# A change to a kernel

A Trainium2 kernel in raw Bass. Each change is traced through the code before it is run; then its result is given, and at the end why.

## The inputs

From the reference program:

~~~python
D_MODEL = 1024
BATCH = 1
SEQ = 512
DEPTH = 1
DEC_BATCH = 1
DEC_SEQ = 512
PAST_LEN = 128
GRID_W = 64
N_MIXERS = 3
EPS = 1e-6
NA_HEADS = 16
NA_HEAD_DIM = D_MODEL // NA_HEADS
NA_MAX_KH = 8
NA_KW = 16
POOL_WINDOWS = (2, 4, 8, 16)
POOL_GROUPS = 4
POOL_GROUP_DIM = D_MODEL // POOL_GROUPS
GLA_HEADS = 4
GLA_DK = D_MODEL // 2
GLA_DV = D_MODEL
GLA_HEAD_K = GLA_DK // GLA_HEADS
GLA_HEAD_V = GLA_DV // GLA_HEADS
GLA_GATE_RANK = 16
GLA_GATE_TAU = 16.0
GLA_CHUNK = 64
GLA_IN_WIDTH = 2 * GLA_DK + 2 * GLA_DV + 2 * GLA_GATE_RANK
N_EXPERTS = 16
EC_CAPACITY = 2
D_EXPERT = 2048
kernel_name = 'hybrid_bidir_encoder_na_pool_gla_ec'
_drawn_inputs = setup_inputs
def setup_inputs(seed: int = 0) -> dict:
    key = jax.random.key(seed)
    ks = jax.random.split(key, 24)
    n_a, n_b, n_c = _mixer_counts()
    nrm = jax.random.normal
    f32 = jnp.float32
    return {
        'x_prompt': nrm(ks[0], (BATCH, SEQ, D_MODEL), f32),
        'x_sample': nrm(ks[1], (DEC_BATCH, DEC_SEQ, D_MODEL), f32),
        'norm_mix_g': 1.0 + 0.02 * nrm(ks[2], (DEPTH, D_MODEL), f32),
        'norm_ffn_g': 1.0 + 0.02 * nrm(ks[3], (DEPTH, D_MODEL), f32),
        'final_norm_g': 1.0 + 0.02 * nrm(ks[4], (D_MODEL,), f32),
        'na_w_qkv': nrm(ks[5], (n_a, D_MODEL, 3 * D_MODEL), f32) * D_MODEL ** -0.5,
        'na_rpb': 0.02 * nrm(ks[6], (n_a, NA_HEADS, 2 * NA_MAX_KH - 1, 2 * NA_KW - 1), f32),
        'na_w_o': nrm(ks[7], (n_a, D_MODEL, D_MODEL), f32) * D_MODEL ** -0.5,
        'pool_w': nrm(ks[8], (n_b, POOL_GROUPS, POOL_GROUP_DIM, POOL_GROUP_DIM), f32) * POOL_GROUP_DIM ** -0.5,
        'pool_scale': 1.0 + 0.02 * nrm(ks[9], (n_b, D_MODEL), f32),
        'gla_w_in': nrm(ks[10], (n_c, D_MODEL, GLA_IN_WIDTH), f32) * D_MODEL ** -0.5,
        'gla_w_gate_f': nrm(ks[11], (n_c, GLA_GATE_RANK, GLA_DK), f32) * GLA_GATE_RANK ** -0.5,
        'gla_b_gate_f': 0.1 * nrm(ks[12], (n_c, GLA_DK), f32),
        'gla_w_gate_b': nrm(ks[13], (n_c, GLA_GATE_RANK, GLA_DK), f32) * GLA_GATE_RANK ** -0.5,
        'gla_b_gate_b': 0.1 * nrm(ks[14], (n_c, GLA_DK), f32),
        'gla_norm_g': 1.0 + 0.02 * nrm(ks[15], (n_c, GLA_DV), f32),
        'gla_w_o': nrm(ks[16], (n_c, GLA_DV, D_MODEL), f32) * GLA_DV ** -0.5,
        'router_w': nrm(ks[17], (DEPTH, D_MODEL, N_EXPERTS), f32) * D_MODEL ** -0.5,
        'moe_w_gate': nrm(ks[18], (DEPTH, N_EXPERTS, D_MODEL, D_EXPERT), f32) * D_MODEL ** -0.5,
        'moe_w_up': nrm(ks[19], (DEPTH, N_EXPERTS, D_MODEL, D_EXPERT), f32) * D_MODEL ** -0.5,
        'moe_w_down': nrm(ks[20], (DEPTH, N_EXPERTS, D_EXPERT, D_MODEL), f32) * D_EXPERT ** -0.5,
    }
def setup_inputs(seed=0):
    import zlib
    import numpy as np
    out = dict(_drawn_inputs(seed))
    spreads = {}
    factors = {'norm_mix_g': 5.91, 'norm_ffn_g': 3.479, 'final_norm_g': 2.87, 'na_rpb': 7.863}
    for name, (base, spread) in spreads.items():
        noise = np.random.default_rng([zlib.crc32(name.encode()), seed]).standard_normal(out[name].shape)
        drawn = base * np.exp(spread * noise) if base else spread * noise
        out[name] = __import__('jax').numpy.asarray(drawn.astype(out[name].dtype))
    for name, factor in factors.items():
        out[name] = (out[name] * factor).astype(out[name].dtype)
    return out
~~~

## The kernel

This version passes the check below. Parts that the changes do not touch are left out, as marked.

~~~python
import numpy as np
import concourse.bass as bass
from concourse import mybir
from contextlib import ExitStack
F32 = mybir.dt.float32
F32R = mybir.dt.float32r
U32 = mybir.dt.uint32
ALU = mybir.AluOpType
ACT = mybir.ActivationFunctionType
AX = mybir.AxisListType
P = 128
D = 1024
T = 512
TRUNKS = 2
# ... lines 15 to 18 left out
HEADS = 16
HD = D // HEADS
E = 16
CAP = 2 * T // E
# ... lines 23 to 28 left out
WIN = 2 * P
WIN_COL = [min(max(QCOLS * i - KW // 2, 0), GRID_W - WIN // ROWS) for i in range(TILES)]
KIND = [0, 1, 1, 2]
PAIRED = 2
HALF_TILES = TILES // 2
# ... lines 34 to 36 left out
GC = GROUP * HD
RAW_SLOTS = 8
SLOTS = 4
PAIR = 2048
# ... lines 41 to 48 left out
O_JOBS = [(f"o{n}", b) for n, b in enumerate((5, 0, 1, 5, 0, 1, 5, 0))]
QK_JOBS = [("q0", 5), ("k0", 0), ("q1", 1), ("k1", 5)]
V_JOBS = [("v0", 0), ("v1", 1), ("v2", 0), ("v3", 1)]
STAGES = {
    "pre": QK_JOBS,
    "first": [*V_JOBS, *QK_JOBS],
    "second": [*W_JOBS, *QK_JOBS],
    "third": [*V_JOBS, *W_JOBS_THIRD, *QK_JOBS],
    "last": [*W_JOBS, *O_JOBS],
}
GROUP_STAGES = ("first", "second", "third", "last")
PAIRS = [("q", 0), ("k", 0), ("v", 0), ("v", 1), ("q", 1), ("k", 1), ("w", 0), ("q", 2), ("k", 2), ("v", 2), ("v", 3),
         ("w", 1), ("q", 3), ("k", 3), ("w", 2), ("w", 3)]
FRONT_PAIRS = TRUNKS * len(PAIRS)
ROUTER_BANKS = (2, 6)
SPLIT_ORDER = [*range(KC // 2, KC), *range(KC // 2)]
PIECES = 2 * TILES
IDLE_BANK = 2
Q_PARTS = 4
K_PARTS = 2
RSTD_BANKS = (6, 6)
FIRST_K_BANK = 4
K_BANK = 5
PAIR_BANKS = (6, 2)
def stage_name(g):
    return GROUP_STAGES[g]
def pair_number(b, what, g):
    if g >= GROUPS:
        b, g = b + 1, g - GROUPS
    return len(PAIRS) * b + PAIRS.index((what, g))
def slot_of(what, g):
    return PAIRS.index((what, g)) % SLOTS
def b_last(b, kind):
    return b + 1 < TRUNKS or kind != "last"
def jobs_before(b, g, bank):
    counts = [sum(k == bank for _, k in STAGES[n]) for n in ("pre", *GROUP_STAGES)]
    return b * sum(counts) + (0 if g is None else sum(counts[:g + 1]))
def turn(b, g, job):
    jobs = STAGES["pre" if g is None else stage_name(g)]
    at = [n for n, _ in jobs].index(job)
    bank = jobs[at][1]
    return bank, jobs_before(b, g, bank) + sum(k == bank for _, k in jobs[:at])
AHEAD = 3
FIN_TILES = TRUNKS * TILES
FIN_SQUARE = 1
WHOLE_PAIRS = (14, 15)
HT_AFTER = 6
QUARTER = 32
QUARTERS = P // QUARTER
PART_AT = P
LISTS = 2 * TRUNKS * E
PICK_STEPS = 3 * (CAP // 8) - 1
SCALED_TILES = (FIN_TILES - 2, FIN_TILES - 1)
SQUARE_ORDER = (0, *range(FIN_SQUARE + 1, TILES), *SCALED_TILES, *range(TILES, SCALED_TILES[0]))
LAST_BEST = (2 + PICK_STEPS + 2 + 4) + 2 + PICK_STEPS - 1
EARLY_BANK = 1
THIRD_SLOTS = (2, 3)
THIRD_KC = 4
FIRST_SPLIT = 4
# ... lines 108 to 113 stand in the diff
def encoder_kernel(nc, x, x_t, g_mix, g_ffn_col, g_ffn, g_fin, w_qkv, bias, w_o, router_w, w_gate, w_up, w_down, identity, y):
    h_dram = nc.dram_tensor("h_rows", [TRUNKS * T, D], F32).ap()
    u_dram = nc.dram_tensor("u_rows", [TRUNKS * T, D], F32).ap()
    wqkv_v = w_qkv.rearrange("(k p) n -> p k n", p=P)
    wo_v = w_o.rearrange("(k p) n -> p k n", p=P)
    with ExitStack() as ctx:
        def sb(name, shape, dt=F32):
            return ctx.enter_context(nc.sbuf_tensor(name, shape, dt))
        def sem(name):
            return ctx.enter_context(nc.semaphore(name))
        ident = sb("ident", [P, P])
        rw = sb("rw", [P, KC, QUARTER])
        adder = sb("adder", [P, E])
        aff = sb("aff", [P, TILES, 2, TRUNKS * E])
        lg = sb("lg", [P, TILES, E])
        g_col = sb("g_col", [P, KC])
        gf_col = sb("gf_col", [P, KC])
        ssq = sb("ssq", [P, 28 + PIECES])
        var = sb("var", [P, 28])
        sdev = sb("sdev", [P, 28])
        rstd = sb("rstd", [P, 28])
        newt = sb("newt", [P, 3, 28])
        mx = sb("mx", [P, 2, TILES])
        nmx = sb("nmx", [P, 2, TILES])
        psum_row = sb("psum_row", [P, 2, TILES])
        rinv = sb("rinv", [P, 2, TILES])
        lstat = sb("lstat", [P, TRUNKS, 3, TILES])
        with ExitStack() as attended:
            piece = attended.enter_context(nc.sbuf_tensor("piece", [P, D // 2], F32))
        topv = sb("topv", [LISTS, CAP])
        topi = sb("topi", [LISTS, CAP], U32)
        topt_all = sb("topt", [P, 3, CAP], U32)
        gv_all = sb("gv", [P, 2, CAP])
        gi = sb("gi", [LISTS, 2, CAP])
        topt, gv = topt_all[0:LISTS, :, :], gv_all[0:LISTS, :, :]
        pick = topt_all[:, :, 0:TRUNKS * E].bitcast(F32)
        lows = topt_all[:, 0:2, TRUNKS * E:CAP].bitcast(F32)
        part_lg = gv_all[:, :, :].rearrange("p a s -> p (a s)")
        gate_w = sb("gate_w", [P, E])
        rows = sb("rows", [P, E], U32)
        first_rows_at = sb("first_rows_at", [CAP, 1], U32)
        def sb_line(name, shape, dt=F32):
            return ctx.enter_context(nc.sbuf_tensor(name, shape, dt, align_bytes=LINE))
        with ExitStack() as front:
            ut_high = front.enter_context(nc.sbuf_tensor("ut_high", [P, KC * T], F32R, align_bytes=LINE))
            ut_rest = front.enter_context(nc.sbuf_tensor("ut_rest", [P, KC * T], F32R, align_bytes=LINE))
        xt_high, xt_rest = sb_line("xt_high", [P, D], F32R), sb_line("xt_rest", [P, D], F32R)
        ht_high, ht_rest = sb_line("ht_high", [P, D], F32R), sb_line("ht_rest", [P, D], F32R)
        raw_more = sb_line("raw_more", [P, 2, PAIR])
        raw = sb_line("raw", [P, SLOTS, PAIR])
        with ExitStack() as shares:
            third = shares.enter_context(nc.sbuf_tensor("third", [P, 2 * SLOTS, PAIR], F32, align_bytes=LINE))
        w_high = sb_line("w_high", [P, SLOTS, PAIR], F32R)
        w_rest = sb_line("w_rest", [P, SLOTS, PAIR], F32R)
        xh = sb_line("xh", [P, TILES, D])
        arena = sb_line("arena", [P, TILES, D])
        early = sb_line("early", [P, TILES * D])
        v_all = sb_line("v", [P, SHARED, TILES, GC])
        v = v_all[:, 0, :, :]
        grow = sb_line("grow", [P, D])
        with ExitStack() as attention:
            bias_sb = attention.enter_context(nc.sbuf_tensor("bias_sb", [P, 2, 3, WIN], F32, align_bytes=LINE))
# ... lines 176 to 185 left out
        bias_of = (bias_sb, early[:, 4 * T:4 * T + PAIRED * 3 * WIN].rearrange("p (a c k) -> p a c k", a=PAIRED, c=3))
# ... lines 187 to 190 left out
        lists_at = 4 * T + PAIRED * 3 * WIN
# ... lines 192 to 208 left out
        ps = ctx.enter_context(nc.psum_tensor("ps", [P, 8 * BANK], F32))
        def bank(b, n=1):
            return ps[:, b * BANK:(b + n) * BANK]
# ... lines 212 to 222 left out
        bias_in = [sem(f"bias_in{s}") for s in range(2)]
        xe_in = [sem(f"xe_in{i}") for i in range(TILES)]
        next_xt_in = [sem(f"next_xt_in{n}") for n in range(2)]
        piece_in, piece_done = sem("piece_in"), sem("piece_done")
        xh_in = sem("xh_in")
        grow_in = sem("grow_in")
        full = {k: sem(f"full{k}") for k in (0, 1, 5)}
        free = {k: sem(f"free{k}") for k in (0, 1, 5)}
        raw_in = [sem(f"raw_in{j}") for j in range(RAW_SLOTS)]
        voff_in = sem("voff_in")
        h_out = sem("h_out")
        u_out = sem("u_out")
        gathered = sem("gathered")
        scattered = sem("scattered")
        ys_free = sem("ys_free")
        h_in = [sem(f"h_in{n}") for n in range(FIN_TILES // 2)]
        whole_done = sem("whole_done")
        y_out = sem("y_out")
        high_done = sem("high_done")
        rest_done = sem("rest_done")
        rest_half = sem("rest_half")
        zeros_done = sem("zeros_done")
        pair_used = sem("pair_used")
        ssq_xa, ssq_xd = sem("ssq_xa"), sem("ssq_xd")
        ssq_f = sem("ssq_f")
        rstd_x = sem("rstd_x")
        rstd_f = sem("rstd_f")
        ssq_h = sem("ssq_h")
        rstd_done = sem("rstd_done")
        var_done = sem("var_done")
        sdev_done = sem("sdev_done")
        norm_step = sem("norm_step")
        scaled = sem("scaled")
        rows_scaled = sem("rows_scaled")
        uth_done = sem("uth_done")
        utr_done = sem("utr_done")
        s_mm = sem("s_mm")
        max_done = sem("max_done")
        nmx_done = sem("nmx_done")
        exp_done = sem("exp_done")
        pt_mm = sem("pt_mm")
        pt_act, pt_dve = sem("pt_act"), sem("pt_dve")
        pv_mm = sem("pv_mm")
        rinv_done = sem("rinv_done")
        norm_done = sem("norm_done")
        ot_done = sem("ot_done")
        oth_done = sem("oth_done")
        rt_mm = sem("rt_mm")
        rt_act, rt_dve = sem("rt_act"), sem("rt_dve")
        rt_used = sem("rt_used")
        part_mm, part_done = sem("part_mm"), sem("part_done")
        rw_done = sem("rw_done")
        lg_step = sem("lg_step")
        lexp_done = sem("lexp_done")
        aff_done = sem("aff_done")
        afft_mm = sem("afft_mm")
        top_step = sem("top_step")
        top_done = sem("top_done")
        route_mm = sem("route_mm")
        route_done = sem("route_done")
        first_done = sem("first_done")
        gate_done = sem("gate_done")
        early_in = sem("early_in")
        early_scaled = sem("early_scaled")
        early_mm = sem("early_mm")
        early_xt_done = sem("early_xt_done")
        early_done = sem("early_done")
        early_silu = sem("early_silu")
        first_half = sem("first_half")
        home_in = [sem(f"home_in{i}") for i in range(SLOTS)]
        third_in = [sem(f"third_in{m}") for m in range(2)]
        third_early, third_used = sem("third_early"), sem("third_used")
        third_silu_done, third_hid_done = sem("third_silu_done"), sem("third_hid_done")
        half_silu, half_hid = sem("half_silu"), sem("half_hid")
        first_xt_done = sem("first_xt_done")
        xt_mm, xth_done, xtr_done = sem("xt_mm"), sem("xth_done"), sem("xtr_done")
        silu_done, hid_done = sem("silu_done"), sem("hid_done")
        ht_mm, hth_done, htr_done = sem("ht_mm"), sem("hth_done"), sem("htr_done")
        last_in = sem("last_in")
        y_last = sem("y_last")
        ssq_d = sem("ssq_d")
        ssq_l = sem("ssq_l")
        rstd_l = sem("rstd_l")
        last_done = sem("last_done")
        h_done = sem("h_done")
        first_half_down = sem("first_half_down")
        last_step = sem("last_step")
        g_copied = sem("g_copied")
        weighted = sem("weighted")
        fin_act = sem("fin_act")
        ys_done = sem("ys_done")
        fin_done = sem("fin_done")
        final_g = bank(0, 2)
        block = ctx.enter_context(nc.Block())
        def ordered(table, h):
            n = TRUNKS * E
            lists = table[h * n:(h + 1) * n, :] if h == 0 else table[h * n:(h + 1) * n, ::-1]
            return lists.rearrange("e (a s) -> e a s", a=1).broadcast_to([n, 2, CAP])
        def body_q(e, i):
            return FRONT_Q + GU_PAIRS // SLOTS + (2 * (GU_PAIRS + D_PAIRS) // SLOTS) * e + i // SLOTS
        def body_turn(e, i):
            return GU_PAIRS // RAW_SLOTS + (2 * (GU_PAIRS + D_PAIRS) // RAW_SLOTS) * e + i // RAW_SLOTS
        def pairs_before(e):
            return SLOTS * (body_q(e, 0) - FRONT_Q)
        def wait_full(eng, b, g, job):
            bank, before = turn(b, g, job)
            eng.wait_ge(full[bank], before + 1)
            return bank
        def wait_copied(eng, b, g, job):
            bank, before = turn(b, g, job)
            eng.wait_ge(free[bank], before + 1)
        ot_last = [ut_high[:, n * 2 * T:(n + 1) * 2 * T].rearrange("p (f t) -> p f t", f=2) for n in range(2)]
        def ot_of(g):
            return ot_last if stage_name(g) == "last" else (ot_high, ot_rest)
        def head_count(b, g):
            return HEADS * b + GROUP * g
        @block.sync
        def _(sp):
            def load(q, j, src):
                if not (isinstance(q, int) and q == 0):
                    sp.wait_ge(rest_done, SLOTS * (q - 1) + j + 1)
                sp.dma_start(raw[:, j, :].rearrange("p (k n) -> p k n", k=src.shape[1]), src).then_inc(raw_in[j], 16)
            def gate_up_rows(e, h, jj):
                rows_ = (w_gate, w_up)[jj % 2][bass.ds(e * D + (jj // 2) * 2 * P, 2 * P), h * HALF:(h + 1) * HALF]
                return rows_.rearrange("(k p) n -> p k n", p=P)
            def down_rows(e, h, jj):
                return w_down[bass.ds(e * F + h * HALF + jj * 2 * P, 2 * P), :].rearrange("(k p) n -> p k n", p=P)
            def load_pair(e, i, src):
                sp.wait_ge(rest_done, SLOTS * (body_q(e, i) - RAW_SLOTS // SLOTS) + i % SLOTS + 1)
# ... lines 352 to 397 left out
            def load_bias(b, g, p):
# ... lines 399 to 402 left out
                if b or g:
                    sp.wait_ge(max_done, TILES * (head_count(b, g) - GROUP + PAIRED * (p + 1)))
                if p and g == 0:
                    sp.wait_ge(utr_done, KC * (b + 1))
                h = GROUP * g + PAIRED * p
                sp.dma_start(bias_of[p].rearrange("p a c k -> p a (c k)"),
                             bias[h * P:(h + PAIRED) * P, :].rearrange("(a p) k -> p a k", p=P)).then_inc(bias_in[p], 16)
            def load_part(slot, part, parts, what, done):
                at, of = slice(part * PAIR // parts, (part + 1) * PAIR // parts), slice(part * KC // parts, (part + 1) * KC // parts)
# ... lines 412 to 488 left out
        def _(pool):
# ... lines 490 to 497 left out
            for b in range(TRUNKS):
# ... lines 499 to 502 left out
                if b + 1 < TRUNKS:
                    pool.wait_ge(s_mm, HEADS * (b + 1))
                    pool.wait_ge(max_done, TILES * HEADS * (b + 1))
                    for n in range(2):
                        half = slice((1 - n) * KC // 2, (2 - n) * KC // 2)
# ... lines 508 to 512 left out
                if b + 1 == TRUNKS:
                    pool.wait_ge(route_done, 1)
                    pool.wait_ge(max_done, TILES * (head_count(b, GROUPS - 1) + PAIRED))
# ... lines 516 to 564 left out
        def _(act):
            def high(q, j):
                act.wait_ge(raw_in[j], 16 * (q + 1))
                nc.scalar.copy(w_high[:, j, :], raw[:, j, :]).then_inc(high_done, 1)
# ... lines 569 to 573 left out
            def root(c):
                act.wait_ge(var_done, c + 2)
                cols = slice(TILES * c, TILES * (c + 1) if c < 3 * TRUNKS else TILES * c + 1)
# ... lines 577 to 590 left out
            def shift_v(b, g):
                wait_copied(act, b, g, "v2")
                wait_copied(act, b, g, "v3")
                act.dma_start(v_off_all[0:HD, :, :, :], v_all[HD:P, :, 0:TILES - 1, :]).then_inc(voff_in, 16)
                act.dma_start(v_off_all[HD:P, :, :, :], v_all[0:HD, :, 1:TILES, :]).then_inc(voff_in, 16)
            def split_ot(A, g, p):
                act.wait_ge(pv_mm, A + PAIRED * (p + 1))
# ... lines 598 to 621 left out
            def first_high(slot, part, parts, ready, done):
                at = slice(part * PAIR // parts, (part + 1) * PAIR // parts)
                act.wait_ge(ready, 16)
                nc.scalar.copy(w_high[:, slot, at], raw[:, slot, at]).then_inc(done, 1)
# ... lines 626 to 744 left out
            for kc in range(KC):
                if kc % 2 == 0:
                    part = kc // 2
                    first_high(0, part, Q_PARTS, wq_in[part] if part < Q_PARTS - 1 else raw_in[0],
                               q_high if part < Q_PARTS - 1 else high_done)
# ... lines 750 to 754 left out
            first_high(1, 1, K_PARTS, raw_in[1], high_done)
# ... lines 756 to 824 left out
            def highs(e, lo, hi):
                for i in range(lo, hi):
                    q, before = (FRONT_Q + i // SLOTS, 0) if e is None else (body_q(e, i), body_turn(e, i))
# ... lines 828 to 832 left out
                    if split_first:
                        act.wait_ge(home_in[i - FIRST_SPLIT], 16)
                    else:
                        act.wait_ge(raw_in[i % RAW_SLOTS], 16 * ((FRONT_Q if i % RAW_SLOTS < SLOTS else 0) + before))
                    src = homes[i - FIRST_SPLIT] if split_first else raws[i % RAW_SLOTS]
                    nc.scalar.copy(w_high[:, i % SLOTS, :], src).then_inc(high_done, 1)
            nc.scalar.preload_act_table(ACT.Silu)
            act.sem_inc(high_done, GU_PAIRS + FIRST_SPLIT)
# ... lines 841 to 873 left out
            act.wait_ge(gate_done, TRUNKS)
# ... lines 875 to 913 left out
        def _(dve):
            def rest(q, j, r=None, first=None):
                dve.wait_ge(high_done, SLOTS * q + j + 1)
                src = homes[first] if first is not None else raws[j if r is None else r]
                nc.vector.tensor_tensor(w_rest[:, j, :], src, w_high[:, j, :].bitcast(F32), ALU.subtract).then_inc(rest_done, 1)
            def half_rest_of(q, j, half):
                at = slice(half * PAIR // 2, (half + 1) * PAIR // 2)
                dve.wait_ge(high_done, SLOTS * q + j + 1)
                return nc.vector.tensor_tensor(w_rest[:, j, at], raw[:, j, at], w_high[:, j, at].bitcast(F32), ALU.subtract)
            def first_over_rms(lo):
                cols, n = slice(lo, lo + 2), 2 * lo
# ... lines 925 to 937 left out
            def mean_square(c):
                cols = slice(TILES * c, TILES * (c + 1) if c < 3 * TRUNKS else TILES * c + 1)
# ... lines 940 to 950 left out
            def one_over_rms(c, mean_done=False):
                if not mean_done:
                    mean_square(c)
                cols = slice(TILES * c, TILES * (c + 1) if c < 3 * TRUNKS else TILES * c + 1)
# ... lines 955 to 970 left out
            def biased(A, b, g, hh):
# ... lines 972 to 975 left out
                for i in range(TILES):
                    a, tile = i // HALF_TILES, HALF_TILES * half + i % HALF_TILES
                    nc.vector.tensor_tensor_reduce(out=scores[hh % 2][:, i, :], in0=bank(PAIR_BANKS[hh % 2], 2)[:, i * WIN:(i + 1) * WIN],
# ... lines 979 to 996 left out
            def copy_q(b, g, m):
                k = wait_full(dve, b, g, f"q{m}")
                dve.wait_ge(rstd_t_done, b + 1)
                nc.vector.scalar_tensor_tensor(out=qt[:, m, :], in0=bank(k), scalar=HD ** -0.5, in1=rstd_t,
# ... lines 1001 to 1005 left out
            def add_out(b, g, what, lo, hi):
                for n in range(lo, hi):
                    k = wait_full(dve, b, g, f"{what}{n}")
                    part = xh[:, n // 2, (n % 2) * BANK:(n % 2 + 1) * BANK]
                    nc.vector.tensor_tensor(part, bank(k), part, ALU.add).then_inc(free[k], 1)
# ... lines 1011 to 1027 left out
            def first_rest(slot, part, parts, ready, count, done):
                at = slice(part * PAIR // parts, (part + 1) * PAIR // parts)
                dve.wait_ge(ready, count)
                nc.vector.tensor_tensor(w_rest[:, slot, at], raw[:, slot, at], w_high[:, slot, at].bitcast(F32), ALU.subtract).then_inc(done, 1)
# ... lines 1032 to 1061 left out
                copy_pt(A, 0)
                copy_pt(A, 1)
                if picking:
                    for k in range(1, 6):
                        best_eight(0, k)
                rest_pair(b, "w", 0)
                rest_pair(b, "q", 2)
                copy_q(b, g, 0)
                copy_k(b, g, 0)
                split_ot(b, g, 0)
                biased(A, b, g, 2)
                biased(A, b, g, 3)
                normalise_rows(A, 2)
                normalise_rows(A, 3)
                copy_q(b, g, 1)
                copy_pt(A, 2)
                copy_pt(A, 3)
                if picking:
                    best_eight(0, 6)
                    best_eight(0, 7)
                split_ot(b, g, 1)
            def second_group(b):
                g, A = 1, head_count(b, 1)
                biased(A, b, g, 0)
                biased(A, b, g, 1)
                copy_last_k(b, g)
                add_out(b, g, "w", 0, 1)
                normalise_rows(A, 0)
                add_out(b, g, "w", 1, 3)
                normalise_rows(A, 1)
                add_out(b, g, "w", 3, 5)
                copy_pt(A, 0)
                copy_pt(A, 1)
                add_out(b, g, "w", 5, 7)
                rest_pair(b, "k", 2)
                add_out(b, g, "w", 7, 8)
                split_ot(b, g, 0)
                biased(A, b, g, 2)
                biased(A, b, g, 3)
                rest_pair(b, "v", 2)
                normalise_rows(A, 2)
                normalise_rows(A, 3)
                copy_q(b, g, 0)
                rest_pair(b, "v", 3)
                copy_k(b, g, 0)
                copy_pt(A, 2)
                copy_pt(A, 3)
                copy_q(b, g, 1)
                split_ot(b, g, 1)
            def third_group(b):
                g, A = 2, head_count(b, 2)
                biased(A, b, g, 0)
                biased(A, b, g, 1)
                rest_pair(b, "w", 1)
                normalise_rows(A, 0)
                copy_last_k(b, g)
                normalise_rows(A, 1)
                rest_pair(b, "q", 3)
                copy_pt(A, 0)
# ... lines 1121 to 1131 stand in the diff
                rest_pair(b, "w", 2)
                normalise_rows(A, 2)
                normalise_rows(A, 3)
                if b == 0:
                    mean_square(1)
                copy_q(b, g, 0)
                rest_pair(b, "w", 3)
                copy_k(b, g, 0)
                copy_pt(A, 2)
                copy_pt(A, 3)
                split_ot(b, g, 1)
                if b == 0:
                    one_over_rms(1, True)
            def last_group(b):
                g, A, picking = 3, head_count(b, 3), b + 1 == TRUNKS
                biased(A, b, g, 0)
                biased(A, b, g, 1)
                copy_q(b, 2, 1)
                normalise_rows(A, 0)
                normalise_rows(A, 1)
                if b + 1 < TRUNKS:
                    diagonals(b + 1)
                copy_last_k(b, g)
                copy_pt(A, 0)
                copy_pt(A, 1)
                if picking:
                    merge(0)
                if b + 1 < TRUNKS:
                    rest_pair(b, "q", GROUPS)
                biased(A, b, g, 2)
                biased(A, b, g, 3)
                add_out(b, g, "w", 0, 1)
                normalise_rows(A, 2)
                add_out(b, g, "w", 1, 3)
                normalise_rows(A, 3)
                add_out(b, g, "w", 3, 4)
                split_ot(b, g, 0)
                add_out(b, g, "w", 4, 6)
                copy_pt(A, 2)
                copy_pt(A, 3)
                add_out(b, g, "w", 6, 7)
                if b + 1 < TRUNKS:
                    rest_pair(b, "k", GROUPS)
                add_out(b, g, "w", 7, 8)
                split_ot(b, g, 1)
                if b + 1 < TRUNKS:
                    copy_rstd(b + 1)
                add_out(b, g, "o", 0, 3)
                if b + 1 < TRUNKS:
                    split_x(b + 1, 0, 2)
                copy_h(b, 0)
                add_out(b, g, "o", 3, 5)
                if b + 1 < TRUNKS:
                    rest_pair(b, "v", GROUPS)
                copy_h(b, 1)
                add_out(b, g, "o", 5, 7)
                if b + 1 < TRUNKS:
                    split_x(b + 1, 2, KC // 2)
                copy_h(b, 2)
                add_out(b, g, "o", 7, 8)
# ... lines 1192 to 1198 left out
            def fill_lists(b):
                dve.wait_ge(afft_mm, b + 1)
                for h in range(2):
                    half = slice(h * ROWS // 2, (h + 1) * ROWS // 2)
# ... lines 1203 to 1210 left out
            def tables(b):
                link(nc.vector.tensor_scalar(topt[:, 0, :], topi[:, :], GRID_W - 1, ROWS.bit_length() - 1, ALU.bitwise_and, ALU.logical_shift_left))
                link(nc.vector.tensor_scalar(topt[:, 1, :], topi[:, :], GRID_W.bit_length() - 1, None, ALU.logical_shift_right))
                for h in range(2):
                    lists = slice(h * n, (h + 1) * n)
# ... lines 1216 to 1219 left out
            def merge(b):
# ... lines 1221 to 1230 left out
                on, of = slice(b * CAP, (b + 1) * CAP), slice(b * E, (b + 1) * E)
                nc.vector.scalar_tensor_tensor(out=rows[on, :], in0=pick[on, 2, of], scalar=float(b * T), in1=low_i[on, of],
                                               op0=ALU.add, op1=ALU.add).then_inc(route_done, 1)
                nc.vector.tensor_tensor(gate_w[on, :], high_v[on, of], low_v[on, of], ALU.max).then_inc(gate_done, 1)
                dve.wait_ge(gate_done, b + 1)
            dve.wait_ge(g_in, 16)
            for kc in range(KC):
                if kc % 2 == 0:
# ... lines 1239 to 1241 left out
                    else:
                        first_rest(0, part, Q_PARTS, high_done, 1, rest_done)
                split_x(0, kc, kc + 1)
            first_rest(1, 0, K_PARTS, k_high, 1, q_rest)
            first_rest(1, 1, K_PARTS, high_done, 2, rest_done)
# ... lines 1247 to 1320 left out
            def rests(e, lo, hi):
                for i in range(lo, hi):
                    rest(FRONT_Q + i // SLOTS if e is None else body_q(e, i), i % SLOTS, i % RAW_SLOTS)
            dve.sem_inc(rest_done, GU_PAIRS + FIRST_SPLIT)
# ... lines 1325 to 1328 left out
            rest(body_q(0, FIRST_SPLIT), 0, None, 0)
            dve.wait_ge(xtr_done, 1)
            for n in range(2):
                dve.wait_ge(xt_mm, n + 1)
                weights = gf_col[:, n * KC // 2:(n + 1) * KC // 2].rearrange("p (k a) -> p k a", a=1).broadcast_to([P, KC // 2, CAP])
                nc.vector.tensor_tensor(by_chunk[:, n * KC // 2:(n + 1) * KC // 2, :],
                                        bank(ROW_BANKS[n])[:, 0:WIN].rearrange("p (k t) -> p k t", k=KC // 2), weights,
                                        ALU.mult).then_inc(first_xt_done, 1)
            rest(body_q(0, FIRST_SPLIT), 1, None, 1)
# ... lines 1338 to 1341 left out
            rest(body_q(0, FIRST_SPLIT), 2, None, 2)
            rest(body_q(0, FIRST_SPLIT), 3, None, 3)
            dve.wait_ge(first_half, 1)
            dve.wait_ge(rest_done, SLOTS * body_q(0, FIRST_SPLIT) + 2)
# ... lines 1346 to 1396 left out
            def add_last(n):
                cols = slice(n * BANK, (n + 1) * BANK)
                nc.vector.scalar_tensor_tensor(out=last_h[:, cols], in0=bank(4 + n), scalar=gate_w[:, E - 1:E], in1=last_h[:, cols],
                                               op0=ALU.mult, op1=ALU.add).then_inc(h_done, 1)
            def weight_last(n):
                cols = slice(n * BANK, (n + 1) * BANK)
# ... lines 1403 to 1429 left out
        def _(pe):
# ... lines 1431 to 1436 left out
            def w(j, lo, n):
                return w_high[:, j, lo:lo + n], w_rest[:, j, lo:lo + n]
# ... lines 1439 to 1445 left out
            def project_t(b, g, job, n, lo=0, hi=KC):
# ... lines 1447 to 1455 left out
                for step in range(lo, hi):
# ... lines 1457 to 1459 left out
                    at = slice(kc * T, (kc + 1) * T)
# ... lines 1461 to 1464 left out
            def project_v(b, g, lo, n):
                j = n % SLOTS
                out = [bank(open_job(b, g, f"v{i}")).rearrange("p (a n) -> p a n", a=SHARED) for i in (lo, lo + 1)]
                if lo == 0:
                    pe.wait_ge(high_done, n + SHARED)
                for i in (0, 1):
                    for kc in range(KC):
                        at = slice(kc * T + (lo + i) * P, kc * T + (lo + i + 1) * P)
                        for tokens in (ut_high, ut_rest):
                            nc.tensor.matmul(out[i], tokens[:, at], w_high[:, j:j + SHARED, kc * GC:(kc + 1) * GC],
# ... lines 1475 to 1477 left out
                for i in (0, 1):
                    for kc in range(KC):
                        at = slice(kc * T + (lo + i) * P, kc * T + (lo + i + 1) * P)
# ... lines 1481 to 1501 left out
            def score(A, b, g, hh):
# ... lines 1503 to 1509 left out
                if not (isinstance(A, int) and A + hh < PAIRED):
                    pe.wait_ge(pt_dve, A + hh - 1)
                    pe.wait_ge(pt_act, A + hh - 1)
                for i in range(HALF_TILES):
                    tile = HALF_TILES * half + i
                    lo = WIN_COL[tile] * ROWS
                    for a in range(PAIRED):
                        at, on = (HALF_TILES * a + i) * WIN, slice(a * HD, (a + 1) * HD)
                        last = nc.tensor.matmul(bank(PAIR_BANKS[half], 2)[:, at:at + WIN], qt[on, p, tile * P:(tile + 1) * P],
                                                kt[on, p, lo:lo + WIN], start=True, stop=True)
                last.then_inc(s_mm, 1)
            def turn_probabilities(A, hh):
                pe.wait_ge(norm_done, TILES * (A + hh + 1))
                for i in range(TILES):
                    for c in range(2):
                        at = i * WIN + c * P
                        last = nc.tensor.transpose(bank(PAIR_BANKS[hh % 2], 2)[:, at:at + P], scores[hh % 2][:, i, c * P:(c + 1) * P], ident[:, :])
                last.then_inc(pt_mm, 1)
            def values(A, b, g, hh):
# ... lines 1529 to 1539 left out
                if isinstance(A, int) and A + hh == 2 * HEADS - GROUP:
                    pe.wait_ge(gate_done, 1)
                for i in range(HALF_TILES):
                    tile = HALF_TILES * half + i
                    row = WIN_COL[tile] * ROWS
                    for c in range(2):
                        for a in range(PAIRED):
                            at, head = (HALF_TILES * a + i) * WIN + c * P, PAIRED * p + a
                            vals = (v_off_all if row % P else v_all)[:, g % SHARED, row // P + c, head * HD:(head + 1) * HD]
                            last = nc.tensor.matmul(bank(4)[a * HD:(a + 1) * HD, tile * P:(tile + 1) * P], vals, pt[half][:, at:at + P],
# ... lines 1550 to 1687 left out
            def whole_gate_up(kc, n, gate_at, up_at, start, stop):
                lhs = early_xt[:, kc * CAP:(kc + 1) * CAP]
                if n == 2:
                    slot, cols = THIRD_SLOTS[kc // THIRD_KC], slice(kc % THIRD_KC * BANK, (kc % THIRD_KC + 1) * BANK)
# ... lines 1692 to 1695 left out
                cols = slice(k * HALF + n * BANK, k * HALF + (n + 1) * BANK)
# ... lines 1697 to 1699 left out
            def early_gate_up(kc):
                for r in (2 * (kc // 2), 2 * (kc // 2) + 1):
                    pe.wait_ge(raw_in[r], 16 * ((FRONT_Q if r < SLOTS else 0) + 1))
                for n in range(2):
                    last = whole_gate_up(kc, n, slice(CAP, P), slice(0, CAP), kc == 0, kc == KC - 1)
# ... lines 1705 to 1726 left out
                pe.wait_ge(part_done, TILES * b + i + 1)
                nc.tensor.matmul(bank(4)[:, i * E:(i + 1) * E], part_lg[:, :], adder[:, :], start=True, stop=True).then_inc(rt_used, 1)
            def before_groups(b):
                n = pair_number(b, "q", 0)
                for job, pair in (("k0", n + 1), ("q1", n)):
                    project_t(b, None, job, pair)
                score(head_count(b, 0), b, 0, 0)
                score(head_count(b, 0), b, 0, 1)
                project_t(b, None, "k1", n + 1)
            def first_queries():
                q_slot = slot_of("q", 0)
                def product(m, kc, high_x, high_w):
                    at, cols = slice(kc * T, (kc + 1) * T), slice(kc * GC + m * P, kc * GC + (m + 1) * P)
                    return nc.tensor.matmul(bank((5, 1)[m]), (w_high if high_w else w_rest)[:, q_slot, cols], (ut_high if high_x else ut_rest)[:, at],
                                            start=kc == 0 and high_x and high_w, stop=kc == KC - 1 and not high_x)
                for kc in range(KC):
                    if kc % 2 == 0:
                        part = kc // 2
                        if part < Q_PARTS - 1:
                            pe.wait_ge(q_high, part + 1)
                        else:
                            pe.wait_ge(high_done, 1)
                    pe.wait_ge(uth_done, kc + 1)
                    for m in range(2):
                        product(m, kc, True, True)
                    if kc % 2 == 0:
                        if part < Q_PARTS - 1:
                            pe.wait_ge(q_rest, part + 1)
                        else:
                            pe.wait_ge(rest_done, 1)
                    for m in range(2):
                        product(m, kc, True, False)
                    pe.wait_ge(utr_done, kc + 1)
                    for m in range(2):
                        last = product(m, kc, False, True)
                        if kc == KC - 1:
                            last.then_inc(full[(5, 1)[m]], 1)
            def idle_products(n):
                for _ in range(n):
                    nc.tensor.matmul(bank(IDLE_BANK)[:, (TILES - 1) * P:TILES * P], v[:, 0, 0:P], v[:, 0, 0:P], start=True, stop=True)
            pe.wait_ge(zeros_done, 2)
            idle_products(10)
            first_queries()
            project_t(0, None, "k0", 1)
            project_t(0, None, "k1", 1, 0, 3)
            spread_rstd(0)
            project_t(0, None, "k1", 1, 3, 6)
            score(0, 0, 0, 0)
            score(0, 0, 0, 1)
            project_t(0, None, "k1", 1, 6)
            for b in range(TRUNKS):
                if b:
                    turn_lists(0)
                first_group(b)
                second_group(b)
                third_group(b)
                last_group(b)
                if b + 1 < TRUNKS:
                    before_groups(b + 1)
# ... lines 1786 to 1791 stand in the diff
            early_gate_up(0)
            turn_lists(1)
            for kc in range(1, KC):
                _, last = early_gate_up(kc)
            last.then_inc(early_done, 1)
            def early_third(lo, hi):
                for kc in range(lo, hi):
                    if kc % THIRD_KC == 0:
                        pe.wait_ge(third_in[kc // THIRD_KC], 32)
                    _, last = whole_gate_up(kc, 2, slice(CAP, P), slice(0, CAP), kc == 0, kc == KC - 1)
                return last
            early_third(0, 1)
            turn_idle(4)
            turn_tables(1)
            early_third(1, KC).then_inc(third_early, 1)
            def first_rows():
                pe.wait_ge(gathered, 16)
                for kc in range(KC):
                    n, at = kc // (KC // 2), kc % (KC // 2) * CAP
                    if kc == KC // 2:
                        pe.wait_ge(gate_done, TRUNKS)
                    last = nc.tensor.transpose(bank(ROW_BANKS[n])[:, at:at + CAP], xg[0:CAP, kc * P:(kc + 1) * P], ident[0:CAP, 0:CAP])
                    if kc % (KC // 2) == KC // 2 - 1:
                        last.then_inc(xt_mm, 1)
            def rows_t(e, before):
                pe.wait_ge(rows_scaled, e)
                if before is not None:
                    pe.wait_ge(htr_done, before)
                for kc in range(KC):
                    last = nc.tensor.transpose(bank(6, 2)[:, kc * P:(kc + 1) * P], xg[:, kc * P:(kc + 1) * P], ident[:, :])
                    if kc % (KC // 2) == KC // 2 - 1:
                        last.then_inc(xt_mm, 1)
            def gate_up(s, q_of, first=0, end=GU_PAIRS):
                for i in range(first, end):
                    j = i % SLOTS
                    pe.wait_ge(rest_done, SLOTS * q_of(i) + j + 1)
                    for k in range(2):
                        kc = 2 * (i // 2) + k
                        at = slice(kc * P, (kc + 1) * P)
                        last = products([(bank(2 * (i % 2) + n), xt_high[:, at], xt_rest[:, at], *w(j, k * HALF + n * BANK, BANK),
                                          kc == 0, kc == KC - 1) for n in range(2)])
                    last.then_inc(pair_used, 1)
            def down(s, h, q_of, lo, first=0, end=D_PAIRS, lhs=(ht_high, ht_rest)):
                pe.wait_ge(htr_done, s + 1)
                for i in range(lo + first, lo + end):
                    j = i % SLOTS
                    pe.wait_ge(rest_done, SLOTS * q_of(i) + j + 1)
                    for k in range(2):
                        c = 2 * (i - lo) + k
                        at = slice(c * P, (c + 1) * P)
                        last = products([(bank(4 + n), lhs[0][:, at], lhs[1][:, at], *w(j, k * D + n * BANK, BANK),
                                          h == 0 and c == 0, h == 1 and c == 7) for n in range(2)])
                    last.then_inc(pair_used, 1)
            def fourth(i):
                j, what = i % SLOTS, i % 2
                pe.wait_ge(rest_done, SLOTS * body_q(0, i) + j + 1)
                for k in range(THIRD_KC):
                    kc = THIRD_KC * ((i - FIRST_SPLIT) // 2) + k
                    at = slice(kc * P, (kc + 1) * P)
                    last = products([(bank(FOURTH_BANKS[what]), xt_high[:, at], xt_rest[:, at], *w(j, k * BANK, BANK), kc == 0, kc == KC - 1)])
                last.then_inc(pair_used, 1)
            def hidden_t(s, lo=0, hi=HALF // P):
                if not isinstance(s, int):
                    pe.wait_ge(hid_done, s + 1)
                elif s == 0:
                    pe.wait_ge(half_hid if lo == 0 else hid_done, 1)
                    pe.wait_ge(third_hid_done, 1)
                else:
                    pe.wait_ge(hid_done, s + 1)
                for c in range(lo, hi):
                    src = third_hid if isinstance(s, int) and s == 1 and c < BANK // P else hid
# ... lines 1863 to 1869 stand in the diff
                if kc == KC // 2:
                    pe.wait_ge(first_xt_done, 2)
                _, last = whole_gate_up(kc, 2, slice(0, CAP), slice(CAP, P), kc == 0, kc == KC - 1)
            last.then_inc(third_used, 1)
            for kc in range(KC):
                _, last = whole_gate_up(kc, 0, slice(0, CAP), slice(CAP, P), kc == 0, kc == KC - 1)
            last.then_inc(first_half, 1)
            for kc in range(KC):
                gate, up = whole_gate_up(kc, 1, slice(0, CAP), slice(CAP, P), kc == 0, kc == KC - 1)
                if kc % 2:
                    gate.then_inc(pair_used, 1)
                    up.then_inc(pair_used, 1 if kc < KC - 1 else 1 + FIRST_SPLIT)
            pe.wait_ge(xtr_done, 2)
            hidden_t(0, 0, BANK // P)
            fourth(4)
            hidden_t(0, BANK // P)
            for i in range(5, GU_PAIRS):
                fourth(i)
            def rest_of_expert(e):
                at = lambda s: lambda i: body_q(e, s + i)
                rows_t(e + 1, 2 * e + 1)
                pe.wait_ge(ys_done, e + 1)
                down(2 * e, 0, at(0), 8)
                pe.wait_ge(xtr_done, e + 3)
                hidden_t(2 * e + 1)
                gate_up(2 * e + 2, at(12))
                down(2 * e + 1, 1, at(0), 20)
                hidden_t(2 * e + 2)
            rest_of_expert(0)
            with pe.Fori(1, E - 1) as e:
                gate_up(2 * e + 1, lambda i: body_q(e, i))
                rest_of_expert(e)
            at = lambda s: lambda i: body_q(E - 1, s + i)
            gate_up(2 * E - 1, at(0))
            pe.wait_ge(ys_done, E)
            down(2 * E - 2, 0, at(0), 8, 0, 2)
            hidden_t(2 * E - 1)
            down(2 * E - 2, 0, at(0), 8, 2, 4)
            down(2 * E - 1, 1, at(0), 12, 0, 2, lhs=(xt_high, xt_rest))
            pe.wait_ge(whole_done, 1)
            for i in WHOLE_PAIRS:
                pe.wait_ge(raw_in[i % RAW_SLOTS], 16 * body_turn(E - 1, i))
            for n in range(2):
                for i in WHOLE_PAIRS:
                    r = i % RAW_SLOTS
                    for k in range(2):
                        c = 2 * (i - 12) + k
                        last = nc.tensor.matmul(bank(4 + n), whole[:, (c - 4) * P:(c - 3) * P],
                                                raws[r][:, k * D + n * BANK:k * D + (n + 1) * BANK], start=False, stop=c == 7)
                last.then_inc((first_half_down, pair_used)[n], 1 if n == 0 else len(WHOLE_PAIRS))
def bias_layout(rpb):
    q, k = np.arange(P), np.arange(WIN)
    out = []
    for i in (0, 1, 3):
        qc, kcol = QCOLS * i + q // ROWS, WIN_COL[i] + k // ROWS
        start = np.clip(qc - KW // 2, 0, GRID_W - KW)
        inside = (kcol[None] >= start[:, None]) & (kcol[None] < start[:, None] + KW)
        dr = (k % ROWS)[None] - (q % ROWS)[:, None] + KH - 1
        dc = np.where(inside, kcol[None] - qc[:, None] + KW - 1, 0)
        out.append(np.where(inside[None], rpb[:, dr, dc], np.float32(MASKED)))
    return np.ascontiguousarray(np.stack(out, 2).reshape(HEADS * P, 3 * WIN))
# ... lines 1931 to 1959 left out
~~~

## The check

Each version is built for the chip and then run in the instruction-level simulator with its race detector on. The run must end, and the outputs must be finite and agree with the reference within bounds. A version can fail by a data race, a semaphore race, a deadlock, NaN or inf, wrong values, a read of memory that it has not written, or a refusal by the build. The simulator fills memory that was never written with NaN and refuses most reads of bytes that still belong to an earlier tile. The race detector takes semaphore waits and drains, with what follows from them, as order. Queue order serves between TensorE's matmuls and transposes, except in the row-tile case below; on another engine it does not order a compute instruction's write after an earlier compute instruction's read, whatever the distance. It also counts as data races, when nothing orders them, two engines on one PSUM bank and 32-partition quadrant, reads included; two matmuls from different row tiles of one tiling mode into one bank and quadrant; and two Pool instructions in which different Q7 cores both read or both write the same 16 partitions, the cores being counted from each operand's start partition. A wait on an engine's compute instruction covers its earlier compute instructions. Most reads of SBUF or PSUM bytes last written under another tensor's name are refused, padding included.

## Change 1, to the kernel above

~~~diff
--- before.py
+++ after.py
@@ -108,6 +108,7 @@
 THIRD_BANKS = (5, 7)
 FOURTH_BANKS = (0, 2)
 TURN_BANK = 4
+IDLE_BANKS = (4, 6)
 LIST_BANKS = (4, 6)
 TABLE_BANKS = (4, 6)
 ROW_BANKS = (4, 6)
@@ -1121,11 +1122,11 @@
                 copy_pt(A, 1)
                 if b + 1 == TRUNKS:
                     tables(0)
-                add_out(b, g, "w", 0, 1)
+                add_out(b, g, "w", 0, 2)
                 half_rest_pair(b, "k", 3, 0, rest_half)
-                add_out(b, g, "w", 1, 3)
+                add_out(b, g, "w", 2, 4)
                 half_rest_pair(b, "k", 3, 1, rest_done)
-                add_out(b, g, "w", 3, 8)
+                add_out(b, g, "w", 4, 8)
                 split_ot(b, g, 0)
                 biased(A, b, g, 2)
                 biased(A, b, g, 3)
@@ -1786,6 +1787,13 @@
             def turn_idle(n):
                 for _ in range(n):
                     nc.tensor.transpose(bank(TURN_BANK)[:, 3 * P:4 * P], ident[:, :], ident[:, :])
+            def split_idle(n):
+                pe.wait_ge(high_done, SLOTS * body_q(0, FIRST_SPLIT) + 1)
+                pe.wait_ge(gate_done, TRUNKS)
+                for _ in range(n):
+                    for a in range(PAIRED):
+                        on = slice(a * HD, (a + 1) * HD)
+                        nc.tensor.matmul(bank(IDLE_BANKS[a])[:, WIN:2 * WIN], w_high[on, 0, 0:P], w_high[on, 0, P:P + WIN], start=True, stop=True)
             pe.wait_ge(early_xt_done, 1)
             wait_copied(pe, TRUNKS - 1, GROUPS - 1, "o6")
             wait_copied(pe, TRUNKS - 1, GROUPS - 1, "o7")
@@ -1863,7 +1871,7 @@
                     last = nc.tensor.transpose(bank(6, 2)[:, c * P:(c + 1) * P], src[:, c * P:(c + 1) * P], ident[:, :])
                 if hi == HALF // P:
                     last.then_inc(ht_mm, 1)
-            turn_idle(16)
+            split_idle(10)
             first_rows()
             pe.wait_ge(first_xt_done, 1)
             for kc in range(KC):
~~~

### Trace

1. The diff, hunk by hunk.
- Hunk 1 adds `IDLE_BANKS = (4, 6)`.
- Hunk 2 regroups the `add_out` ranges in `third_group` from (0,1),(1,3),(3,8) to (0,2),(2,4),(4,8). It touches `full`, `free`, `xh`, `rest_half` and `rest_done`.
- Hunk 3 adds `split_idle(n)`: waits on `high_done` and `gate_done`, then matmuls that read `w_high` slot 0 and write banks 4 and 6, columns `WIN:2 * WIN`.
- Hunk 4 replaces `turn_idle(16)` with `split_idle(10)` ahead of `first_rows()`.

2. Hunk 2, coverage. Jobs w0 to w7 each still appear once and in order, so `xh[:, n // 2, ...]` gets the same eight sums and `free[k]` the same counts.

3. Hunk 2, deadlock. VectorE now waits `full` of w1 before the `rest_half` increment, and `full` of w3 before the `rest_done` increment of pair ("k", 3). In `STAGES["third"]` the jobs run v, then `W_JOBS_THIRD`, then `QK_JOBS`. Does TensorE wait on that k rest before finishing w1 or w3? The w jobs use pair ("w", 1), whose rest is issued earlier in `third_group`. The TensorE body of `third_group` and `W_JOBS_THIRD` are left out. `turn` counts bank uses in list order, which places q0 and k0 after all w jobs on their banks; no printed line makes a w job wait for the k rest.

4. Hunk 3, operands. `HD` = 1024 / 16 = 64, so `on` is 0:64 for a = 0 and 64:128 for a = 1. The stationary operand is [64, 128] and the moving operand `P:P + WIN` is columns 128 to 384, [64, 256], inside `PAIR` = 2048. The output is 128 partitions by columns 256 to 512, inside one bank of 512 fp32. Both operands are F32R in SBUF, start on the same partition, 0 or 64, and the output starts on partition 0. The Trainium skill, "TensorE: Matmul & The Clock Gate", requires the row position to match the operands' start partition at 0, 32, 64 or 96, and these values meet that.

5. Row tiles within `split_idle`. Trip 0 writes a = 0 (rows 0 to 63) to bank 4 and a = 1 (rows 64 to 127) to bank 6; trips 5 and 9 repeat this. Each bank sees one row tile of the 64-row mode, so no two row tiles share a bank here.

6. TensorE neighbours. The following transposes of `first_rows` read `xg[0:CAP, ...]` with `CAP` = 2 × 512 / 16 = 64, so rows 0 to 63. They write `ROW_BANKS` = (4, 6) at `at = kc % 4 * 64`, columns 0 to 256, taking `KC` = 8. Bank 4 (kc 0 to 3): the idle matmuls and the transposes both use rows 0 to 63, one row tile, and queue order serves.

7. Bank 6 (kc 4 to 7). The last idle matmul, trip 9 with a = 1, wrote bank 6 from rows 64 to 127, 128 output columns, all four quadrants. The transpose at kc = 4 writes bank 6 with 64 contracted rows from partition 0, and its output has 128 partitions, since `xg[0:CAP, kc * P:(kc + 1) * P]` is [64, 128] and lands as [128, 64]. The Trainium skill, "TensorE: Matmul & The Clock Gate", describes a transpose as a matmul in transpose mode. Both are therefore 64-row by 128-column matmuls, from row tile 64 and row tile 0. Are they ordered? Queue order does not serve across row tiles of one tiling mode in one bank and quadrant. The columns differ (256 to 512 against 0 to 256), but the Trainium skill, "PSUM — Partial Sum Buffer", says different row tiles may not use one bank together and that software must synchronise them.

8. What waits stand between? The idle matmuls carry no `then_inc`, and no drain follows. `pe.wait_ge(gathered, 16)` waits on a DMA, and `pe.wait_ge(gate_done, TRUNKS)` at kc = 4 waits on VectorE's `merge`, already met inside `split_idle`. Neither producer waits on a TensorE instruction issued after the idle matmuls. The first such increment is `xt_mm` at kc = 3, which covers the earlier matmuls, but only the other engines wait on it; TensorE reaches `pe.wait_ge(first_xt_done, 1)` only after all eight transposes. So kc = 4 to 7 write bank 6 from row tile 0 with nothing ordering them after the row tile 64 writes to the same bank and quadrants. The removed `turn_idle` used the full 128 rows and bank 4 alone, so this pair is new.

9. Other engines on banks 4 and 6 before the idle writes. Bank 6, `TABLE_BANKS[1]`, is written by `turn_tables(1)`; the body of `merge` is mostly left out. `gate_done` reaches 2 at the last instruction of `merge(1)`, and a wait on it covers VectorE's earlier instructions. `split_idle` takes that wait before its first matmul, so VectorE's earlier reads are ordered.

10. Readers after. VectorE reads `bank(ROW_BANKS[n])[:, 0:WIN]` after `xt_mm` reaches n + 1. The increment sits on a later TensorE instruction and covers the idle matmuls. With `start=True` the idle writes clear written-bits of banks 4 and 6, and no accumulation there is printed as open; their data in columns 256 to 512 is not read by that line.

11. The read of `w_high` slot 0. ScalarE runs `act.sem_inc(high_done, GU_PAIRS + FIRST_SPLIT)` and then copies pair `FIRST_SPLIT` = 4 into slot 4 % 4 = 0. The wait value `SLOTS * body_q(0, FIRST_SPLIT) + 1` equals the one in `rest(body_q(0, FIRST_SPLIT), 0, None, 0)` with j = 0, so it marks that copy. The bytes are written under the name `w_high` before the read. The next write of slot 0 is pair 8; its guard in `highs` is left out, and `fourth(4)` reads the same slot later in TensorE's queue.

12. Deadlock on the new `high_done` wait. The copy waits on `home_in[0]`; further waits at lines 828 to 832 are left out. On VectorE the matching `rest` precedes the wait on `xt_mm`, which the passing code survives. No printed line makes the copy depend on `first_rows`.

13. Weighing. Steps 2 to 5 and 9 to 12 show no printed fault; steps 3 and 12 rest partly on unseen lines. Steps 7 and 8 give a pair present on every schedule: the a = 1 idle matmuls and the kc = 4 transpose, different row tiles of the 64-row mode, in bank 6 without a wait or drain. The forecast is a data race, a PSUM bank conflict on bank 6.

Verdict before the run: it fails with a data race (chance of passing: 35 in 100).

### Result

The version failed with a data race.

~~~text
PsumBankConflict: PSUM bank conflict (core 0): PE WRITE(ps) and the earlier PE WRITE(ps) both use PSUM bank 6, partitions 0-31, and nothing orders them: the earlier instruction is PE instruction #2422 and engine PE is only synchronized with PE instructions through #2388. PSUM collision: two Tensor Engine matmuls from different row tiles (stationary operands at SBUF partitions 64 and 0, tiling mode 64x128) write the same PSUM bank quadrant (partitions 0-127 and 0-127) without ordering. The PE array runs different row tiles of one tiling mode concurrently; on trn2 this is NRT error 1004 (PSUM_COLLISION) at 4 or more fp32 columns per matmul and silently wrong sums at 1-2 columns.
Prior Instruction I-6199 :  PE Matmult out=[dt.float32@ps_set+3328:[[4096, 128], [1, 256]]] in=[dt.float32r@w_high_set+524416:[[8192, 64], [1, 256]], dt.float32r@w_high_set+524288:[[8192, 64], [1, 128]]] start_tensor_calc=True stop_tensor_calc=True tile_size=(64, 128) tile_position=(64, 0) 
Current Instruction I-6206 :  PE Matmult wait:S[gate_done]>=2 out=[dt.float32@ps_set+3072:[[4096, 128], [1, 64]]] in=[dt.float32@ident_set:[[128, 64], [1, 64]], dt.float32@xh_set+512:[[4096, 64], [1, 128]]] start_tensor_calc=True stop_tensor_calc=True is_transpose=True tile_size=(64, 128) tile_position=(0, 0) 
~~~

## Trying a fix

Steps 7 and 8 found it: I-6199 (row tile 64) and I-6206 (row tile 0) both write bank 6, and TensorE is synchronized only through #2388, before #2422. A semaphore from the last idle matmul, awaited at `kc == KC // 2`, must supply the order; bank 4 needs none.

~~~diff
--- before.py
+++ after.py
@@ -297,4 +297,5 @@
         half_silu, half_hid = sem("half_silu"), sem("half_hid")
         first_xt_done = sem("first_xt_done")
+        idle_done = sem("idle_done")
         xt_mm, xth_done, xtr_done = sem("xt_mm"), sem("xth_done"), sem("xtr_done")
         silu_done, hid_done = sem("silu_done"), sem("hid_done")
@@ -1794,5 +1795,6 @@
                     for a in range(PAIRED):
                         on = slice(a * HD, (a + 1) * HD)
-                        nc.tensor.matmul(bank(IDLE_BANKS[a])[:, WIN:2 * WIN], w_high[on, 0, 0:P], w_high[on, 0, P:P + WIN], start=True, stop=True)
+                        last = nc.tensor.matmul(bank(IDLE_BANKS[a])[:, WIN:2 * WIN], w_high[on, 0, 0:P], w_high[on, 0, P:P + WIN], start=True, stop=True)
+                last.then_inc(idle_done, 1)
             pe.wait_ge(early_xt_done, 1)
             wait_copied(pe, TRUNKS - 1, GROUPS - 1, "o6")
@@ -1818,4 +1820,5 @@
                     n, at = kc // (KC // 2), kc % (KC // 2) * CAP
                     if kc == KC // 2:
+                        pe.wait_ge(idle_done, 1)
                         pe.wait_ge(gate_done, TRUNKS)
                     last = nc.tensor.transpose(bank(ROW_BANKS[n])[:, at:at + CAP], xg[0:CAP, kc * P:(kc + 1) * P], ident[0:CAP, 0:CAP])
~~~

The last idle matmul raises `idle_done` to 1, and its completion covers all earlier ones, so the bank 6 transposes start after every row tile 64 write. The increment precedes the wait in TensorE's queue and depends on nothing later, so it cannot deadlock. One more semaphore should fit, though some declarations are left out. A later fault, such as slot 0 of `w_high` or the regrouped `add_out` calls, could still have been hidden, but the printed waits speak against it. Chance of passing: 88 in 100.

The patched version passed the check.

The pass confirms that the wait on `idle_done` orders the bank 6 pair; the patched version was not run on a chip. This cures the fault and keeps all four hunks. Only the overlap of idle matmuls with the bank 6 transposes is given up; the bank 4 transposes keep theirs. A wait right before `first_rows()` would also do, but would hold those too. The regrouped `add_out` calls passed with the rest; no run tested them alone.

## Why change 1 failed

The rule stands in the message and in the Trainium skill, "PSUM — Partial Sum Buffer": different row tiles may not use one bank at once, and software must synchronise them. Before the change, `turn_idle(16)` wrote only bank 4, from all 128 rows.

On a chip an overlap raises error 1004 at these widths, by both sources. Four transposes into bank 4 lie between, and whether the two overlap in time is not run.

The trace in hindsight. Steps 7 and 8 decided it, and they hold: the first took the transpose at kc = 4 as a 64-row matmul from row tile 0, the second found no wait that follows the idle matmuls. Steps 3, 9, 11 and 12 rested partly on left-out lines. The run reached `first_rows` of the failing version, so the deadlock doubts of steps 3 and 12 did not stop it. The patched version keeps the regrouped `add_out` ranges, the `high_done` wait and the `w_high` read of step 11, and it ran to the end.

To carry over. When a change adds matmuls that use only some rows of the array, list every earlier or later matmul or transpose of the same tiling mode that writes the same PSUM bank and 32-partition quadrant from another row tile, even at other columns. Between the two, look for a drain, a TensorE wait on a semaphore incremented by the earlier one, or another wait that follows from its completion, because queue order does not cover that pair.
